# A change to a kernel

A Trainium2 kernel in raw Bass. Each change is traced through the code before it is run; then its result is given, and at the end why.

## The inputs

From the reference program:

~~~python
D_MODEL = 2048
BATCH = 1
SEQ = 256
DEPTH = 1
CHUNK = 64
Q_BLOCK = 128
HEAD_DIM = 128
N_HEADS = 4
BRANCH_W = N_HEADS * HEAD_DIM
N_BRANCH = 3
LEFT_CHUNKS = 8
BAND = (LEFT_CHUNKS + 1) * CHUNK
MAX_REL = 128
N_REL = 2 * MAX_REL + 1
QKVG_COLS = N_BRANCH * 4 * BRANCH_W
IN_COLS = QKVG_COLS + N_HEADS + N_BRANCH * D_MODEL
EPS = 1e-6
NEG = -1e30
CTX_LEN = 256
GRID_W = 64
N_DIR = 2
MIX_WIDTH = D_MODEL
GLA_HEADS = 4
GLA_WIDTH = MIX_WIDTH // 2
GLA_DV = GLA_WIDTH // GLA_HEADS
GLA_DK = GLA_DV // 2
GLA_LR = 16
GLA_NORMALIZER = 16.0
MLSTM_HEADS = 4
MLSTM_WIDTH = MIX_WIDTH - GLA_WIDTH
MLSTM_DV = MLSTM_WIDTH // MLSTM_HEADS
MLSTM_DK = MLSTM_DV // 2
D_FF = 128 * ((8 * D_MODEL // 3 + 127) // 128)
CONV_K = 3
PROJ_SIZES = (GLA_HEADS * GLA_DK, GLA_HEADS * GLA_DK, GLA_WIDTH, GLA_WIDTH, GLA_LR,
              MLSTM_HEADS * MLSTM_DK, MLSTM_HEADS * MLSTM_DK, MLSTM_WIDTH, MLSTM_WIDTH,
              N_DIR * 2 * MLSTM_HEADS)
PROJ_WIDTH = sum(PROJ_SIZES)
def setup_inputs(seed=0):
    out = dict(first_inputs(seed))
    for name, value in second_inputs(seed + 1).items():
        if name != "x":
            out[name + "_2"] = value
    return out
def setup_inputs(seed=0):
    import zlib
    import numpy as np
    out = dict(_drawn_inputs(seed))
    spreads = {}
    factors = {'norm_g': 5.242,
     'b_f': 51.096,
     'b_gate': 8.0,
     'qk_norm_g': 8.0,
     'b_mod_2': 18.256,
     'gla_g_norm_2': 26.152,
     'mlstm_g_norm_2': 200.0,
     'conv_b_2': 64.0,
     'ctx_2': 4.028,
     'c_ctx_2': 3.323,
     'g_norm1_2': 6.475,
     'g_norm2_2': 8.0,
     'gla_w_lr_2': 3.074,
     'gla_b_lr_2': 8.0}
    for name, (base, spread) in spreads.items():
        noise = np.random.default_rng([zlib.crc32(name.encode()), seed]).standard_normal(out[name].shape)
        drawn = base * np.exp(spread * noise) if base else spread * noise
        out[name] = __import__('jax').numpy.asarray(drawn.astype(out[name].dtype))
    for name, factor in factors.items():
        out[name] = (out[name] * factor).astype(out[name].dtype)
    return out
~~~

## The kernel

This version passes the check below. Parts that the changes do not touch are left out, as marked.

~~~python
import concourse.bass as bass
from concourse import mybir
import numpy as np
F32 = mybir.dt.float32
F32R = mybir.dt.float32r
ALU = mybir.AluOpType
ACT = mybir.ActivationFunctionType
AX_X = mybir.AxisListType.X
P = 128
T = 256
RT = T // P
D = 2048
KC = D // P
NBLK = 512
UK = 2
SLOTS = 4
BU = KC // UK
HD = 128
HEADS = 4
BW = HEADS * HD
# ... lines 21 to 28 left out
GDV = 256
NORMALIZER = 16.0
DC = D // NBLK
U_QKVG = 0
UPU = BW // P // UK
PAIR = BU + UPU
U_GATE0 = U_QKVG + 12 * BU
U_UP0 = U_GATE0 + DC * BU
U_PAIRS = U_UP0 + DC * UPU
U_OUT = U_PAIRS + 2 * DC * PAIR
U_CTX = U_OUT + DC * BU
U_X = U_CTX + 6 * BU
U_OUT2 = U_X + 12 * BU
# ... lines 42 to 47 left out
def constants():
    t = np.arange(P)
    row, col = t[:, None], t[None, :]
# ... lines 51 to 73 left out
    order, at, parts = {}, 0, []
# ... lines 75 to 80 left out
def level_constants():
    t = np.arange(P)
    row, col = t[:, None], t[None, :]
# ... lines 84 to 99 left out
LSUM, LPAIR = level_constants()
LEVELS = 8
# ... lines 102 to 108 stand in the diff
class Count:
    def __init__(self, eng, sem):
# ... lines 111 to 117 left out
def build(nc, a):
    base = (nc.sbuf_base + 31) // 32 * 32
    def at(name, shape, dtype, kb):
        return nc.alloc_sbuf_tensor_at(name, shape, dtype, offset=base + int(kb * KB))
# ... lines 122 to 124 left out
    a_hi = at("a_hi", [P, KC, T], F32R, 48)
    a_lo = at("a_lo", [P, KC, T], F32R, 64)
# ... lines 127 to 130 left out
    x_sb = at("x_sb", [P, RT, D], F32, 113.5)
# ... lines 132 to 150 left out
    gbias = at("gbias", [P, 1], F32, 206.5)
    stat = at("stat", [P, 64], F32, 206.625)
    vec = at("vec", [P, 160], F32, 207)
    merged = br[0]
# ... lines 155 to 158 left out
    ctx_sb = at("ctx_sb", [P, RT, D], F32, 129.5)
    mvr = at("mvr", [P, 2, P], F32, 153.5)
    mvb = at("mvb", [32, P], F32, 154.5)
    zparts = at("zparts", [P, T], F32, 197.5)
    xres = at("xres", [P, RT, D], F32, 161.5)
# ... lines 164 to 167 left out
    xm = at("xm", [P, RT, 4 * NBLK], F32, 153.5)
    xg = at("xg", [P, RT, 4 * NBLK], F32, 169.5)
# ... lines 170 to 180 left out
    sx = at("sx", [P, 12, 32], F32, 204.5)
    gates = at("gates", [P, RT, D], F32, 153.5)
    state = at("state", [P, 2, HEADS, GDV], F32, 129.5)
    gqT = at("gqT", [P, 2, T], F32, 137.5)
# ... lines 185 to 190 stand in the diff
    rk = at("rk", [P, 4, P], F32, 201.5)
    sc = at("sc", [P, 3, P], F32, 203.5)
# ... lines 193 to 214 left out
    pA, pB, pC, pD = (ps[:, i] for i in range(4))
    ident = C("ident")
# ... lines 217 to 222 left out
    def S(name):
        if name not in sems:
            sems[name] = nc.alloc_semaphore(name)
        return sems[name]
# ... lines 227 to 229 left out
    mod_used, mod_evac, mod_out = S("mod_used"), S("mod_evac"), S("mod_out")
# ... lines 231 to 233 left out
    evac_act, evac_dve = S("evac_act"), S("evac_dve")
    w_in = a["w_in"].rearrange("o (j p) c -> p (o j) c", p=P)
    w_up = a["w_up"].rearrange("o n (j p) c -> p (o n j) c", p=P)
    w_out = a["w_out"].rearrange("o (j p) c -> p (o j) c", p=P)
    w_mod = a["w_mod_2"].rearrange("o (j p) c -> p (o j) c", p=P)
    w_in2 = a["w_in_2"].rearrange("o (j p) c -> p (o j) c", p=P)
    w_out2 = a["w_out_2"].rearrange("o (j p) c -> p (o j) c", p=P)
# ... lines 241 to 248 left out
    def _(sp):
        def unit(q, slot, src):
            if not (isinstance(q, int) and q == 0):
                sp.wait_ge(lo_done, 4 * q + slot + 1 - SLOTS)
            sp.dma_start(raw[:, slot, 0:src.shape[1], 0:src.shape[2]], src).then_inc(raw_in[slot], 16)
        def mod_unit(m, i):
            if not (isinstance(m, int) and 2 * m + i // SLOTS == 0):
                sp.wait_ge(mod_used, BU * m + i + 1 - SLOTS)
            sp.dma_start(mraw[:, i % SLOTS], w_mod[:, UK * i:UK * i + UK, bass.ds(m * NBLK, NBLK)]).then_inc(mod_in[i % SLOTS], 16)
        def units(w, q, col, first=0, count=BU, row=0, mod=None):
            for i in range(count):
                s = first + i
                unit(q + s // SLOTS, s % SLOTS, w[:, row + UK * i:row + UK * i + UK, bass.ds(col, NBLK)])
                if mod:
                    mod(i)
        def every_other(m, half):
            return lambda i: mod_unit(m, 4 * half + i // 2) if i % 2 else None
# ... lines 266 to 283 left out
        units(w_in, 2, NBLK, mod=every_other(0, 1))
# ... lines 285 to 290 left out
        for g in range(DC):
            if g:
                sp.wait_ge(used, U_GATE0 + BU * (g - 1) + 1)
            sp.dma_start(brow[:, :], bg[:, g * NBLK:(g + 1) * NBLK]).then_inc(brow_in, 16)
# ... lines 295 to 299 left out
        with sp.Fori(0, DC) as c:
            for j in range(2):
                sp.wait_ge(used, U_PAIRS + 2 * PAIR * c + (1 if j else 1 - PAIR))
                sp.dma_start(brow[:, :], bg[:, bass.ds((j + 1) * D + c * NBLK, NBLK)]).then_inc(brow_in, 16)
# ... lines 304 to 317 stand in the diff
                sp.wait_ge(lo_done, 4 * q + i + 1 - SLOTS)
                dst = raw[:, slot, :, 0:2 * n].rearrange("p k (s c) -> p k s c", s=2)
                for s in range(2):
                    sp.dma_start(dst[:, :, s], w_up2[:, UK * i:UK * i + UK, s, bass.ds(f, n)]).then_inc(raw_in[slot], 16)
# ... lines 322 to 331 left out
        for n in range(4):
            sp.wait_ge(S("out_done"), n + 1)
            rt, cols = n // 2, slice(n % 2 * D // 2, (n % 2 + 1) * D // 2)
# ... lines 335 to 337 left out
    def _(pool):
        def mod_store(lo, hi):
            with pool.Fori(lo, hi) as m:
                pool.wait_ge(mod_evac, m + 1)
                for g in range(4):
                    pool.dma_start(mod_d[g, :, bass.ds(m * NBLK, NBLK)], mrow[32 * g:32 * g + 2, :]).then_inc(mod_out, 16)
                pool.wait_ge(mod_out, 64 * (m + 1))
# ... lines 345 to 347 left out
        for r in range(2):
            for v in range(2):
                for g in range(4):
                    at_row = 64 * v + 16 * g
                    pool.dma_start(mvr[at_row:at_row + 16, r], mod_d[g, r, v * D:(v + 1) * D].rearrange("(j p) -> j p", p=P)).then_inc(S("mvr_in"), 16)
        pool.dma_start(mvb[:, :], a["b_mod_2"][0, 0:2 * D].rearrange("(j p) -> j p", p=P)).then_inc(S("mvr_in"), 16)
        pool.wait_ge(S("tr_ps"), TR("merged"))
        pool.dma_start(ctx_sb[:], a["ctx_2"].rearrange("o (r p) d -> p (o r) d", p=P)).then_inc(S("ctx_in"), 16)
        pool.dma_start(wsm[:, :, 0:LR], w_in2[:, :, GLR:GLR + LR]).then_inc(S("wsm_in"), 16)
        pool.dma_start(wsm[:, :, LR:2 * LR], w_in2[:, :, MG:MG + LR]).then_inc(S("wsm_in"), 16)
# ... lines 358 to 370 stand in the diff
        pool.dma_start(xres[:], x1_d).then_inc(S("xres_in2"), 16)
        for v in range(2):
            for g in range(4):
                at_row = 64 * v + 16 * g
                pool.dma_start(mvr[at_row:at_row + 16, 0], mod_d[g, 0, (3 + v) * D:(4 + v) * D].rearrange("(j p) -> j p", p=P)).then_inc(S("mvr_in2"), 16)
        pool.dma_start(mvb[:, :], a["b_mod_2"][0, 3 * D:5 * D].rearrange("(j p) -> j p", p=P)).then_inc(S("mvr_in2"), 16)
        wrows = a["conv_w_2"].rearrange("o y x (f p) -> (o y x f) p", p=P)
        n = 9 * FCH
        for t in range(4):
# ... lines 380 to 386 stand in the diff
        pool.wait_ge(used, U_DOWN)
        pool.dma_start(x2_sb[:], x2_d).then_inc(S("x2_in"), 16)
# ... lines 389 to 393 left out
    def _(act):
        me = Count(act, S("act_own"))
# ... lines 396 to 410 left out
        def exp_ln_rsqrt(ss, n, mean_of, out):
            me(act.activation(out, ss, ACT.Ln, scale=1.0 / mean_of, bias=gbias[:, 0:1]))
            return act.activation(out, out, ACT.Exp, scale=-0.5)
        def turned(use, g):
# ... lines 415 to 417 left out
        def head(r, h, i):
            hh = HEADS * r + h
            src = br[r % 2]
# ... lines 421 to 453 left out
        for rt in range(RT):
# ... lines 455 to 462 left out
        def plain_block(B, dst, q0, hooks=None):
# ... lines 464 to 526 left out
        for cb in range(6):
# ... lines 528 to 535 left out
            dst = cm if cb < 3 else cg
# ... lines 537 to 540 left out
        def step(s):
            if s == 13:
                act.wait_ge(S("m_pre"), 1)
                for d in range(2):
                    ins = act.activation(sp8[:, :, d], pre[:, :, d, 1], ACT.Abs)
                me(ins)
                me(act.activation(sx[:, 2], sx[:, 2], ACT.Exp, scale=-1.0))
                act.activation(sx[:, 2], sx[:, 2], ACT.Ln, bias=1.0).then_inc(S("m_sp"), 1)
            if s == 20:
                act.wait_ge(S("m_FM"), 1)
                act.activation(sx[:, 6, 0:16], sx[:, 5, 0:16], ACT.Exp, scale=-1.0).then_inc(S("m_em"), 1)
            if 22 <= s < 30:
                n = s - 22
                act.wait_ge(S("g_dec"), n + 1)
                if n >= 2:
                    act.wait_ge(S("g_la"), n - 1)
                log_sigmoid_part(spd[:, n % 2], ps[:, n % 2]).then_inc(S("g_sp"), 1)
            if 30 <= s < 34:
                m = s - 30
                act.wait_ge(S("g_w"), m + 1)
# ... lines 561 to 588 stand in the diff
            turn[0] += 1
            return ps[:, (turn[0] - 1) % 2]
        def gla_consume(k):
            gc, j = k // 2, k % 2
            h, c = gc // 4, gc % 4
            if j == 0 and gc and c % 2 == 0:
                act.activation(sc[:, 2], take()[:, 0:P], ACT.Copy).then_inc(S("g_free"), 1)
            if k == 32:
                return
            if j == 0 and c == 0:
                bank = take()
                if h:
                    act.wait_ge(S("g_mult"), 8 * h)
                act.activation(gqT[:, 0], bank[:, 0:T], ACT.Copy, scale=SCALE)
                act.activation(gqT[:, 1], bank[:, T:2 * T], ACT.Copy).then_inc(S("g_free"), 1)
            if j == 0:
                bank = take()
                if gc >= 2:
                    act.wait_ge(S("g_o"), gc - 1)
                act.activation(cr[:, c % 2], bank[:, 0:P], ACT.Exp)
                act.activation(fq[:, gc % 2], bank[:, P:2 * P], ACT.Exp).then_inc(S("g_free"), 1)
            bank = take()
            if k >= 2:
                act.wait_ge(S("g_sc"), k - 1)
            act.activation(ek[:, k % 2].rearrange("p l t -> p (l t)"), bank, ACT.Exp).then_inc(S("g_free"), 1)
        for xb in range(12):
            for i in range(2, 10):
# ... lines 616 to 640 stand in the diff
                n = 8 * c + i - 8
                if 0 <= n < DC:
                    act.wait_ge(S("gt_ps"), n + 1)
                    act.activation(gtb[:, n * NBLK:(n + 1) * NBLK], pC, ACT.Copy, scale=-1.0).then_inc(S("gt_in"), 1)
# ... lines 645 to 647 left out
        def ffn_hook(b, i, par, start, finish, nf=2):
# ... lines 649 to 654 left out
            if i == 6 and start:
                act.wait_ge(S("f_T"), b)
                src = pA[:, 0:start * T].rearrange("p (f y x) -> p f y x", f=start, y=4)
# ... lines 658 to 678 left out
        first = me.n
# ... lines 680 to 706 left out
    def _(dve):
        me = Count(dve, S("dve_own"))
# ... lines 709 to 714 left out
        def newton(ss, r, mean_of, t):
            me(dve.tensor_scalar(t, ss, 1.0 / mean_of, EPS, ALU.mult, ALU.add))
            me(dve.tensor_tensor(t, t, r, ALU.mult))
            me(dve.tensor_tensor(t, t, r, ALU.mult))
            me(dve.tensor_scalar(t, t, -0.5, 1.5, ALU.mult, ALU.add))
            me(dve.tensor_tensor(r, r, t, ALU.mult))
        def turned(use, g, scale=None, bias=None):
# ... lines 722 to 804 left out
        def mod_copy(m):
            dve.wait_ge(mod_used, BU * (m + 1))
            if not (isinstance(m, int) and m == 0):
                dve.wait_ge(mod_out, 64 * m)
            dve.tensor_copy(mrow[:, :], pD).then_inc(mod_evac, 1)
# ... lines 810 to 840 left out
        for seg in range(4):
            for b in range(4):
                B = 4 * seg + b
# ... lines 844 to 855 left out
        for c in range(DC):
            splits(U_UP0 // SLOTS, UPU * c + 2, UPU * c + 4)
            dve.wait_ge(used, U_UP0 + UPU * (c + 1))
            cols = slice(c * NBLK, (c + 1) * NBLK)
            dve.tensor_tensor(merged[:, :, cols], gemm_ps[:, (B_UP0 + c) % 2], xn[:, :, cols], ALU.mult).then_inc(evac_dve, 1)
        first = me.n
# ... lines 862 to 873 left out
        def mod_vectors(bank, cols, g, bias):
# ... lines 875 to 880 left out
            me(dve.scalar_tensor_tensor(out=s, in0=s, scalar=1.0, in1=g, op0=ALU.add, op1=ALU.mult))
        def modulation_vectors():
            dve.wait_ge(S("mv_ps"), 1)
            for r in range(2):
# ... lines 885 to 891 stand in the diff
            for i in range(2, 10):
                if c == 0:
                    turned("merged", i - 2)
                splits(U_OUT // SLOTS + 2 * c, i, i + 1)
# ... lines 896 to 899 left out
                if c == DC - 1:
                    turned("ctx", i - 2, vec[:, 108:124], vec[:, 92:108])
                    turned_rest("ctx", i - 2)
            dve.wait_ge(used, U_OUT + BU * (c + 1))
            if c == 0:
# ... lines 905 to 910 stand in the diff
        def small_parts(n):
# ... lines 912 to 917 left out
        for cb in range(6):
            for i in range(2, 10):
# ... lines 920 to 925 left out
                if cb == 1 and i == 5:
                    small_sums(0)
# ... lines 928 to 934 stand in the diff
        G8, FM = t8(4), t8(5, 2)
        bc = lambda ap, n: ap.rearrange("p (o t) -> p o t", o=1).to_broadcast([P, n, P])
        def step(s):
            if s == 10:
                small_parts(1)
            if s == 12:
                small_sums(1)
                dve.wait_ge(S("wsm_in"), 48)
                dve.tensor_tensor(pre_all.rearrange("p (t c) -> p t c", t=4), sm[:, :, LR:2 * LR],
                                  sx[:, 11:12, 0:LR].to_broadcast([P, 4, LR]), ALU.add).then_inc(S("m_pre"), 1)
# ... lines 945 to 977 left out
            if 23 <= s < 31:
# ... lines 979 to 981 left out
                dst = y[:, t, 2 * BW + d * BW:2 * BW + (d + 1) * BW] if t < 2 else la[:, t - 2, d]
                dve.scalar_tensor_tensor(out=dst, in0=ps[:, n % 2], scalar=0.0, in1=spd[:, n % 2],
                                         op0=ALU.min, op1=ALU.subtract).then_inc(S("g_la"), 1)
            if 31 <= s < 35:
                m = s - 31
# ... lines 987 to 999 stand in the diff
                    M = pC[:, d * T:(d + 1) * T]
                    for n, (t, lo, hi) in enumerate(tiles[d]):
                        at0 = 2 * P * n
# ... lines 1003 to 1010 stand in the diff
                        at0 = 2 * P * n
                        dst = mpT[:, at0:at0 + hi - lo]
                        ins = dve.tensor_tensor(dst, qk[:, t * T + lo:t * T + hi], dst, ALU.mult)
                    me(ins)
                    a0, a1 = ((4, 6), (5, 6))[d]
                    for q in (a0, a1):
# ... lines 1017 to 1023 stand in the diff
                    for d in range(2):
                        ins = dve.tensor_tensor(sx[:, 7, 4 + 2 * d:6 + 2 * d], sx[:, 7, 2 * d:2 * d + 2], em[:, :, d, h], ALU.max)
                    me(ins)
                    me(dve.reciprocal(sx[:, 10, 0:4], sx[:, 7, 4:8]))
                    for d in range(2):
                        for rt in range(RT):
                            dst = y[:, rt, D // 2 + h * GDV:D // 2 + (h + 1) * GDV]
                            src = (pD, pA)[d][:, rt * GDV:(rt + 1) * GDV]
                            r = sx[:, 10, 2 * d + rt:2 * d + rt + 1]
                            if d == 0:
                                ins = dve.tensor_scalar(dst, src, r, None, ALU.mult)
                            else:
                                ins = dve.scalar_tensor_tensor(out=dst, in0=src, scalar=r, in1=dst, op0=ALU.mult, op1=ALU.add)
# ... lines 1037 to 1049 stand in the diff
            h, c = gc // 4, gc % 4
            d, rt = c // 2, c % 2
            base_turn = 15 * h + (1, 4, 8, 11)[c]
            q, kk = gqT[:, 0, rt * P:(rt + 1) * P], gqT[:, 1, rt * P:(rt + 1) * P]
            if j == 0:
                dve.wait_ge(S("g_free"), base_turn + 1)
                dve.tensor_tensor(cr[:, rt], cr[:, rt], q if d != rt else kk, ALU.mult)
                dve.tensor_tensor(fq[:, gc % 2], fq[:, gc % 2], q, ALU.mult).then_inc(S("g_f"), 1)
            dve.wait_ge(S("g_free"), base_turn + 2 + j)
            if k:
                dve.wait_ge(S("g_sc"), k)
            dve.tensor_tensor(rk[:], ek[:, k % 2], bc(kk, 4), ALU.mult)
            dve.tensor_tensor(ek[:, k % 2], ek[:, k % 2], bc(q, 4), ALU.mult).then_inc(S("g_mult"), 1)
        def gla_mask(k):
            gc, j = k // 2, k % 2
            d = gc % 4 // 2
            if k == 0:
                dve.wait_ge(S("lsum_in"), 32)
            dve.wait_ge(S("g_sc"), k + 1)
            if k:
                dve.wait_ge(S("g_mask"), k)
            dve.tensor_tensor(masked[:], pC.rearrange("p (l t) -> p l t", l=4), lpair[:, d, 4 * j:4 * j + 4],
                              ALU.mult).then_inc(S("g_masked"), 1)
            dve.wait_ge(S("g_masked"), k + 1)
            if gc and j == 0:
                dve.wait_ge(S("g_o"), gc)
            ins = dve.tensor_reduce(sc[:, j], masked[:].rearrange("p l t -> p t l"), AX_X, ALU.add)
            if j:
                me(ins)
                ins = dve.tensor_tensor(sc[:, 0], sc[:, 0], sc[:, 1], ALU.add)
            ins.then_inc(S("g_mask"), 1)
        for xb in range(12):
            for i in range(2, 10):
# ... lines 1083 to 1100 stand in the diff
                    turned("y", i - 2, vec[:, 0:16])
# ... lines 1102 to 1108 stand in the diff
            dve.wait_ge(S("gt_in"), c + 1)
            if c == 0:
                dve.wait_ge(S("xres_in2"), 16)
            dve.wait_ge(used, U_OUT2 + BU * (c + 1))
            cols = slice(c * NBLK, (c + 1) * NBLK)
            for rt in range(RT):
# ... lines 1115 to 1121 stand in the diff
        diagonals()
        def ffn_hook(b, i, par, start, finish):
            if i == 4 and finish:
                dve.wait_ge(S("f_sil"), b - 1)
                dve.tensor_tensor(fv[:, 0:finish], sil[:, 0:finish], pB[:, 0:finish * T].rearrange("p (f t) -> p f t", f=finish),
                                  ALU.mult).then_inc(S("f_fv"), 1)
# ... lines 1128 to 1145 left out
        def ffn_block(b, par, start=2, finish=2):
            for i in range(2, 10):
                first = isinstance(b, int) and b == 0
# ... lines 1149 to 1158 left out
        first = me.n
# ... lines 1160 to 1186 left out
        for rt in range(RT):
            for half in range(2):
                cols = slice(half * D // 2, (half + 1) * D // 2)
# ... lines 1190 to 1192 left out
    def _(pe):
        def product(u0, slot0, bank, hi, lo, units, chunk0=0, opened=False, after=None, chunks=None, n=NBLK,
                    halfway=None, turning=None, turned=None,
                    turning_next=None):
            if turning:
                turned = turning[0]
# ... lines 1199 to 1228 left out
        def mod_unit(m, i):
            if i == 0:
                if not (isinstance(m, int) and m == 0):
                    pe.wait_ge(mod_evac, m)
            pe.wait_ge(mod_in[i % SLOTS], 16 * (2 * m + i // SLOTS + 1))
            for kk in range(UK):
                k = UK * i + kk
                g = k % 4
                mm = pe.matmul(pD[32 * g:32 * g + 32, :], cs[:, k], mraw[:, i % SLOTS, kk],
                               start=(k < 4), stop=(k >= KC - 4), skip_group_check=True)
            mm.then_inc(mod_used, 1)
# ... lines 1240 to 1254 stand in the diff
                        mm = pe.transpose(out, part, ident)
            mm.then_inc(S("tr_ps"), 1)
# ... lines 1257 to 1268 left out
        def head(r, h, u):
            hh = HEADS * r + h
            src = br[r % 2]
# ... lines 1272 to 1352 left out
        for seg in range(4):
            for b in range(4):
                B = 4 * seg + b
                if B >= 2:
                    pe.wait_ge(evac_act, B - 1)
# ... lines 1358 to 1360 left out
                def after(u):
                    if seg:
                        head(seg - 1, b, u)
                    else:
# ... lines 1365 to 1371 stand in the diff
            if c < 2:
                pe.wait_ge(evac_act, B - 1)
# ... lines 1374 to 1377 left out
        with pe.Fori(0, DC) as c:
            for j in range(2):
                u0 = U_PAIRS + 2 * PAIR * c + PAIR * j
                pe.wait_ge(brow_in, 16 * (DC + 2 * c + j + 1))
                pe.wait_ge(evac_act, 16 + 2 * c + j)
# ... lines 1383 to 1385 left out
                product(u0 + BU, PAIR * j + BU, 1, ys_hi, ys_lo, UPU, chunk0=4 * (j + 1))
        pe.wait_ge(evac_dve, 12)
# ... lines 1388 to 1393 stand in the diff
                        pe.transpose(pC[:, r * P:(r + 1) * P], mvr[:, r], ident)
# ... lines 1395 to 1402 stand in the diff
            else:
                pe.wait_ge(S("sm_in"), n)
# ... lines 1405 to 1408 left out
        for cb in range(6):
            if cb < 2:
                pe.wait_ge(evac_dve, 15 + cb)
# ... lines 1412 to 1418 stand in the diff
                    small_stack(0)
# ... lines 1420 to 1426 stand in the diff
            if s == 7:
                small_product(1)
# ... lines 1429 to 1465 left out
            if 28 <= s < 32:
# ... lines 1467 to 1472 left out
                terms = {(0, 0): (("suf_ex", 0), ("all", 1)), (1, 0): (("suf_ex", 1),),
                         (0, 1): (("pre_ex", 0),), (1, 1): (("all", 0), ("pre_ex", 1))}[t, d]
# ... lines 1475 to 1482 stand in the diff
                    else:
                        pe.wait_ge(evac_act, 30 + 4)
# ... lines 1485 to 1490 left out
                if u == 2:
# ... lines 1492 to 1494 left out
                        pe.matmul(ps[:, t // 2, t % 2 * T:(t % 2 + 1) * T], mkT[:, t * P:(t + 1) * P], mqT[:, :], start=True, stop=True)
                    for d in range(2):
# ... lines 1497 to 1509 stand in the diff
                        out = ps[:, 2 * d + h // 2, h % 2 * GDV:(h % 2 + 1) * GDV]
                        for t in range(RT):
# ... lines 1512 to 1524 stand in the diff
            v = [cm[:, 0, BW:], cm[:, 1, BW:], xm[:, 0, 2 * BW:], xm[:, 1, 2 * BW:]]
            for rt in range(RT):
# ... lines 1527 to 1536 left out
        pe_turn = [0]
# ... lines 1538 to 1542 left out
        def gla_fill(k):
            gc, j = k // 2, k % 2
            h, c = gc // 4, gc % 4
            d, rt = c // 2, c % 2
            if j == 0 and gc and c % 2 == 0:
                dp = (gc - 1) % 4 // 2
                pe.wait_ge(S("g_f"), gc)
                pe.matmul(give()[:, 0:P], cr[:, dp], cr[:, 1 - dp], start=True, stop=True).then_inc(S("g_ps"), 1)
            if k == 32:
                return
# ... lines 1553 to 1559 stand in the diff
                    mm = pe.transpose(bank[:, T + t * P:T + (t + 1) * P], xg[:, t, BW + h * HD:BW + (h + 1) * HD], ident)
# ... lines 1561 to 1576 left out
        def gla_score(k):
            pe.wait_ge(S("g_mult"), k + 1)
            if k:
                pe.wait_ge(S("g_masked"), k)
            for l in range(4):
                mm = pe.matmul(pC[:, l * P:(l + 1) * P], rk[:, l], ek[:, k % 2, l], start=True, stop=True)
            mm.then_inc(S("g_sc"), 1)
        def gla_out(gc):
            h, c = gc // 4, gc % 4
            d, rt = c // 2, c % 2
# ... lines 1587 to 1592 stand in the diff
            pe.matmul(out(rt), fq[:, gc % 2], state[:, d, h], start=(c == 0), stop=False, **kw)
            mm = pe.matmul(out(rt), sc[:, 0], v(rt), start=False, stop=False, **kw)
            if rt == 1:
                pe.wait_ge(S("g_free"), 15 * h + (7 if d == 0 else 14) + 1)
                mm = pe.matmul(out(1 - d), sc[:, 2], v(d), start=False, stop=(d == 1), **kw)
            mm.then_inc(S("g_o"), 1)
        numb, denb = (pD, pA), pC
        for xb in range(12):
            pe.wait_ge(evac_act, 30 + xb - 1)
# ... lines 1602 to 1639 stand in the diff
            mm = pe.transpose(pC[:, t * P:t * P + k], cwr[0:k, t], ident[0:k, 0:k])
        mm.then_inc(S("cw_ps"), 1)
        pe.wait_ge(S("diag_set"), 4)
        def turn_u(b, par, nf):
            pe.wait_ge(evac_act, 42 + b)
# ... lines 1645 to 1652 left out
        def ffn_block(b, par, turned=2, n=NBLK):
            if isinstance(b, int) and b < 2:
                pe.wait_ge(evac_dve, 19 + b)
# ... lines 1656 to 1662 stand in the diff
        with pe.Fori(0, 9) as n:
# ... lines 1664 to 1668 left out
        for c in range(DC):
            if c < 2:
                pe.wait_ge(evac_act, 63 + c)
            else:
                pe.wait_ge(evac_dve, 20 + c - 1)
            def after(u):
# ... lines 1675 to 1711 left out
~~~

## The check

Each version is built for the chip and then run in the instruction-level simulator with its race detector on. The run must end, and the outputs must be finite and agree with the reference within bounds. A version can fail by a data race, a semaphore race, a deadlock, NaN or inf, wrong values, a read of memory that it has not written, or a refusal by the build. The simulator fills memory that was never written with NaN and refuses most reads of bytes that still belong to an earlier tile.

## Change 1, to the kernel above

~~~diff
--- before.py
+++ after.py
@@ -102,7 +102,7 @@
 KB = 1024
 GQ, GK, GV, GG, GLR, MQ, MK, MV, MO, MG = 0, 512, 1024, 2048, 3072, 3088, 3600, 4112, 5136, 6160
 CTX_COLS = (MK, MV, MV + NBLK, GK, GV, GV + NBLK)
-X_COLS = (MQ, MK, MV, MV + NBLK, GQ, GK, GV, GV + NBLK, GG, GG + NBLK, MO, MO + NBLK)
+X_COLS = (MQ, MK, MV, MV + NBLK, GQ, GK, GV, GV + NBLK, MO, MO + NBLK, GG, GG + NBLK)
 LR = 16
 MODS = 24
 MODC = 6 * D
@@ -185,6 +185,7 @@
     cr = at("cr", [P, RT, P], F32, 139.5)
     fq = at("fq", [P, 2, P], F32, 140.5)
     lsum = at("lsum", [P, 2, LEVELS, P], F32, 141.5)
+    hsq = at("hsq", [P, RT, GDV], F32, 151.5)
     lpair = at("lpair", [P, 2, LEVELS, P], BF16, 149.5)
     masked = at("masked", [P, 4, P], F32, 185.5)
     ek = at("ek", [P, 2, 4, P], F32, 197.5)
@@ -304,14 +305,18 @@
                 q = U_PAIRS // SLOTS + 2 * PAIR // SLOTS * c
                 units(w_in, q, GATE0 + (j + 1) * D + c * NBLK, PAIR * j, mod=every_other(8 + c, j))
                 units(w_up, q, c * NBLK, PAIR * j + BU, UPU, row=4 * (j + 1))
-        with sp.Fori(0, DC) as c:
-            units(w_out, U_OUT // SLOTS + 2 * c, c * NBLK)
+        for c in range(DC):
+            units(w_out, U_OUT // SLOTS + 2 * c, c * NBLK, mod=every_other(12 + c // 2, c % 2))
         for i, col in enumerate(CTX_COLS):
-            units(w_in2, U_CTX // SLOTS + 2 * i, col, mod=lambda u: mod_unit(12 + i, u))
+            units(w_in2, U_CTX // SLOTS + 2 * i, col, mod=lambda u: mod_unit(14 + i, u))
         for i, col in enumerate(X_COLS):
-            units(w_in2, U_X // SLOTS + 2 * i, col, mod=every_other(18 + i // 2, i % 2) if i < 4 else None)
-        with sp.Fori(0, DC) as c:
-            units(w_out2, U_OUT2 // SLOTS + 2 * c, c * NBLK, mod=lambda u: mod_unit(20 + c, u))
+            units(w_in2, U_X // SLOTS + 2 * i, col, mod=every_other(20 + i // 2, i % 2) if i < 4 else None)
+        for c in range(DC):
+            for i in range(BU):
+                row = UK * ((i + BU // 2) % BU)
+                unit(U_OUT2 // SLOTS + 2 * c + i // SLOTS, i % SLOTS, w_out2[:, row:row + UK, c * NBLK:(c + 1) * NBLK])
+                if c >= 2:
+                    mod_unit(20 + c, i)
         def ffn_units(q, f, n):
             for i in range(BU):
                 slot = i % SLOTS
@@ -358,13 +363,14 @@
         pool.dma_start(sx[:, 11, 0:LR], a["mlstm_b_gate_2"].rearrange("o d g h -> o (d g h)")[0].partition_broadcast(P)).then_inc(S("wsm_in"), 16)
         pool.dma_start(wlr[0:LR], a["gla_w_lr_2"].rearrange("o d r k -> r (o d) k")).then_inc(S("wlr_in"), 16)
         pool.dma_start(wlr[LR:LR + 1], a["gla_b_lr_2"]).then_inc(S("wlr_in"), 16)
+        mod_store(12, 14)
         pool.wait_ge(evac_dve, 16)
         pool.dma_start(x1_d, xres[:]).then_inc(S("x1_out"), 16)
-        mod_store(12, 20)
+        mod_store(14, 22)
         pool.wait_ge(S("g_state"), 2)
         pool.dma_start(lsum[:], a["lsum"].rearrange("p (d l t) -> p d l t", d=2, l=LEVELS)).then_inc(S("lsum_in"), 16)
         pool.dma_start(lpair[:], a["lpair"].rearrange("p (d l t) -> p d l t", d=2, l=LEVELS)).then_inc(S("lsum_in"), 16)
-        pool.wait_ge(S("y_done"), 1)
+        pool.wait_ge(S("y_ready"), 2 * HEADS)
         pool.wait_ge(S("x1_out"), 16)
         pool.dma_start(gtr[0:4], mod_d[:, 0, 2 * D:3 * D]).then_inc(S("gtr_in"), 16)
         pool.dma_start(gtr[4:5], a["b_mod_2"][:, 2 * D:3 * D]).then_inc(S("gtr_in"), 16)
@@ -380,7 +386,7 @@
             k = min(P, n - P * t)
             pool.dma_start(cwr[0:k, t], wrows[P * t:P * t + k, :]).then_inc(S("cw_in"), 16)
         pool.dma_start(cwr[n - 3 * P:n - 3 * P + FCH, 3], a["conv_b_2"].rearrange("o (f p) -> (o f) p", p=P)).then_inc(S("cw_in"), 16)
-        mod_store(20, 24)
+        mod_store(22, 24)
         pool.wait_ge(evac_dve, 20)
         pool.dma_start(x2_d, xres[:]).then_inc(S("x2_out"), 16)
         pool.wait_ge(S("x2_out"), 16)
@@ -561,28 +567,44 @@
                 if m >= 2:
                     act.wait_ge(S("g_kend"), m - 1)
                 act.activation(kexp[m % 2][:, :], (pC, pA)[m % 2], ACT.Exp).then_inc(S("g_kexp"), 1)
-            if 34 <= s < 66:
-                h, i = (s - 34) // 8, (s - 34) % 8 + 2
+            if 34 <= s < 62:
+                h, i = (s - 34) // 7, (s - 34) % 7 + 2
                 if i == 2:
                     act.wait_ge(S("m_T"), h + 1)
                     act.activation(mkT[:, :], pA, ACT.Copy, scale=SCALE).then_inc(S("m_kT"), 1)
                 if i in (5, 7):
                     act.wait_ge(S("m_arg"), 2 * h + (i == 7) + 1)
                     act.activation(mpT[:, :], mpT[:, :], ACT.Exp, scale=-1.0).then_inc(S("m_exp"), 1)
-                if i == 9:
+                if i == 8:
                     act.wait_ge(S("m_num"), 2 * h + 2)
                     act.activation(sx[:, 7, 0:4], pC[:, 0:4], ACT.Abs).then_inc(S("m_den"), 1)
-            if s == 66:
+            if s == 62:
                 act.wait_ge(S("g_S"), 1)
                 act.activation(state[:, 0].rearrange("p h v -> p (h v)"), ps[:, 0:2].rearrange("p a b -> p (a b)"),
                                ACT.Copy).then_inc(S("g_state"), 1)
-            if 68 <= s <= 100:
-                gla_consume(s - 68)
-            if s >= 77 and (s - 77) % 8 == 0:
-                h = (s - 77) // 8
+            if 64 <= s <= 96:
+                gla_consume(s - 64)
+            if 66 <= s < 70:
+                act.wait_ge(S("m_y"), HEADS)
+                head_squares(HEADS + s - 66)
+                if s == 69:
+                    m = lambda row: sx[:, row, 0:16].rearrange("p (r g) -> p r g", r=RT)[:, :, HEADS:]
+                    exp_ln_rsqrt(m(8), 8, GDV, m(9)).then_inc(S("y_rs_m"), 1)
+            if 74 <= s <= 98 and (s - 74) % 8 == 0:
+                h = (s - 74) // 8
+                act.wait_ge(S("g_y"), h + 1)
+                head_squares(h)
+                m = lambda row: sx[:, row, 0:16].rearrange("p (r g) -> p r g", r=RT)[:, :, h]
+                exp_ln_rsqrt(m(8), 2, GDV, m(9)).then_inc(S("y_rs"), 1)
+            if 73 <= s <= 97 and (s - 73) % 8 == 0:
+                h = (s - 73) // 8
                 act.wait_ge(S("g_o"), 4 * h + 4)
                 act.activation(y[:, :, h * GDV:(h + 1) * GDV], pD.rearrange("p (r v) -> p r v", r=RT),
                                ACT.Copy).then_inc(S("g_y"), 1)
+        def head_squares(g):
+            for rt in range(RT):
+                me(act.activation(hsq[:, rt], y[:, rt, g * GDV:(g + 1) * GDV], ACT.Square,
+                                  accum_out=sx[:, 8, 8 * rt + g:8 * rt + g + 1]))
         turn = [0]
         def take():
             act.wait_ge(S("g_ps"), turn[0] + 1)
@@ -616,25 +638,19 @@
                 splits(U_X // SLOTS + 2 * xb, i, i + 1)
                 step(8 * xb + i)
             act.wait_ge(used, U_X + BU * (xb + 1))
-            dst = (xm, xg, gates)[xb // 4][:, :, xb % 4 * NBLK:(xb % 4 + 1) * NBLK]
+            at_col = ((xb + 2) % 4 if xb >= 8 else xb % 4) * NBLK
+            dst = (xm, xg, gates)[xb // 4][:, :, at_col:at_col + NBLK]
             if xb == 0:
                 act.wait_ge(S("x1_out"), 16)
             act.activation(dst, gemm_ps[:, (B_X + xb) % 2],
-                           ACT.Copy if xb < 8 else ACT.Silu if xb < 10 else ACT.Sigmoid).then_inc(evac_act, 1)
-        for s in range(98, 103):
-            step(s)
-        act.wait_ge(S("m_y"), HEADS)
-        me(act.activation(stat[:, 40:41], gbias[:, 0:1], ACT.Copy))
-        for rt in range(RT):
-            for g in range(8):
-                act.activation(xg[:, rt, g * GDV:(g + 1) * GDV], y[:, rt, g * GDV:(g + 1) * GDV], ACT.Square, accum_out=sx[:, 8, 8 * rt + g:8 * rt + g + 1])
-        me(act.activation(stat[:, 40:41], gbias[:, 0:1], ACT.Copy))
-        exp_ln_rsqrt(sx[:, 8, 0:16], 16, GDV, sx[:, 9, 0:16]).then_inc(S("y_rs"), 1)
+                           ACT.Copy if xb < 8 else ACT.Sigmoid if xb < 10 else ACT.Silu).then_inc(evac_act, 1)
         for c in range(DC):
             for i in range(2, 10):
                 if c == 0:
                     turned("y", i - 2)
                 splits(U_OUT2 // SLOTS + 2 * c, i, i + 1)
+                if c == 0:
+                    step(96 + i)
                 if c and i == 5:
                     act.wait_ge(evac_dve, 16 + c)
                     squares_of(c - 1, xres, lambda rt: y[:, rt, (c - 1) * NBLK:c * NBLK])
@@ -885,7 +901,8 @@
                 mod_vectors(pC[:, r * P:(r + 1) * P], 60 + 32 * r, vec[:, 16:32], pC[:, 2 * P:2 * P + 32])
             for j in range(2):
                 for kc in range(4):
-                    dve.tensor_copy(vec[:, 8 * j + 2 * kc:8 * j + 2 * kc + 2], vec[:, 56 + 2 * j:58 + 2 * j])
+                    at_col = 8 * (1 - j) + 2 * kc
+                    dve.tensor_copy(vec[:, at_col:at_col + 2], vec[:, 56 + 2 * j:58 + 2 * j])
             me(dve.engine_nop())
             dve.engine_nop().then_inc(S("mv_done"), 1)
         for c in range(DC):
@@ -905,6 +922,8 @@
                 dve.wait_ge(S("xres_in"), 16)
             xs = xres[:, :, c * NBLK:(c + 1) * NBLK]
             dve.tensor_tensor(xs, gemm_ps[:, c % 2], xs, ALU.add).then_inc(evac_dve, 1)
+            if c % 2:
+                mod_copy(12 + c // 2)
             if c == 0:
                 dve.wait_ge(S("n_rs"), 2)
                 diagonals()
@@ -928,7 +947,7 @@
                 if cb == 2 and i == 4:
                     dve.wait_ge(S("n_rs"), 3)
                     diagonals()
-            mod_copy(12 + cb)
+            mod_copy(14 + cb)
         pre_all = sx[:, 0:2].rearrange("p a b -> p (a b)")
         pre = pre_all.rearrange("p (t d g h) -> p t d g h", t=4, d=2, g=2)
         t8 = lambda row, t=4: sx[:, row, 0:8 * t].rearrange("p (t d h) -> p t d h", t=t, d=2)
@@ -987,13 +1006,13 @@
                 t, d = m // 2, m % 2
                 dve.wait_ge(S("g_kexp"), m + 1)
                 dve.tensor_tensor(y[:, t, d * BW:(d + 1) * BW], kexp[m % 2][:, :], cg[:, t, 0:BW], ALU.mult).then_inc(S("g_kend"), 1)
-            if 34 <= s < 66:
-                h, i = (s - 34) // 8, (s - 34) % 8 + 2
+            if 34 <= s < 62:
+                h, i = (s - 34) // 7, (s - 34) % 7 + 2
                 if i == 2:
                     dve.wait_ge(S("m_T"), h + 1)
                     dve.tensor_copy(mqT[:, :], pB[:, 0:T]).then_inc(S("m_qT"), 1)
-                if i in (4, 7):
-                    d = i == 7
+                if i in (4, 6):
+                    d = i == 6
                     dve.wait_ge(S("m_QK"), h + 1)
                     if h or d:
                         dve.wait_ge(S("m_num"), 2 * h + d)
@@ -1003,8 +1022,8 @@
                         ins = dve.tensor_scalar(mpT[:, at0:at0 + hi - lo], M[:, lo:hi], G8[:, t, d, h:h + 1], 0.0,
                                                 ALU.subtract, ALU.max)
                     ins.then_inc(S("m_arg"), 1)
-                if i in (5, 8):
-                    d = i == 8
+                if i in (5, 7):
+                    d = i == 7
                     dve.wait_ge(S("m_exp"), 2 * h + d + 1)
                     qk = ps[:, 0:2].rearrange("p a b -> p (a b)")
                     for n, (t, lo, hi) in enumerate(tiles[d]):
@@ -1017,7 +1036,7 @@
                         dst = mpT[:, q * P:(q + 1) * P]
                         ins = dve.tensor_tensor(dst, dst, C("le" if d else "ge"), ALU.mult)
                     ins.then_inc(S("m_s"), 1)
-                if i == 9:
+                if i == 8:
                     dve.wait_ge(S("m_den"), h + 1)
                     dve.wait_ge(S("m_em"), 1)
                     em = t8(6, 2)
@@ -1037,13 +1056,35 @@
                         if d == 0:
                             me(ins)
                     ins.then_inc(S("m_y"), 1)
-            if s == 66:
+            if s == 62:
                 dve.wait_ge(S("g_S"), 1)
                 dve.tensor_copy(state[:, 1].rearrange("p h v -> p (h v)"), ps[:, 2:4].rearrange("p a b -> p (a b)")).then_inc(S("g_state"), 1)
-            if 69 <= s < 101:
-                gla_mult(s - 69)
-            if 70 <= s < 102:
-                gla_mask(s - 70)
+            if 65 <= s < 97:
+                gla_mult(s - 65)
+            if 66 <= s < 98:
+                gla_mask(s - 66)
+            if s == 72:
+                dve.wait_ge(S("y_rs_m"), 1)
+                head_norms(slice(HEADS, 2 * HEADS))
+            if 84 <= s < 88:
+                if s == 84:
+                    dve.wait_ge(evac_act, 40)
+                gated(HEADS + s - 84)
+            if s in (92, 93, 98, 100):
+                h = (92, 93, 98, 100).index(s)
+                dve.wait_ge(S("y_rs"), h + 1)
+                head_norms(slice(h, h + 1))
+                dve.wait_ge(evac_act, 41 + h // 2)
+                gated(h)
+        def head_norms(g):
+            m = lambda row: sx[:, row, 0:16].rearrange("p (r g) -> p r g", r=RT)[:, :, g]
+            newton(m(8), m(9), GDV, m(10))
+        def gated(g):
+            cols = slice(g * GDV, (g + 1) * GDV)
+            for rt in range(RT):
+                ins = dve.scalar_tensor_tensor(out=y[:, rt, cols], in0=y[:, rt, cols], scalar=sx[:, 9, 8 * rt + g:8 * rt + g + 1],
+                                               in1=gates[:, rt, cols], op0=ALU.mult, op1=ALU.mult)
+            ins.then_inc(S("y_ready"), 1)
         tiles = (((0, 0, T), (1, 0, T), (2, 0, T), (3, P, T)), ((0, 0, T), (1, 0, T), (3, 0, T), (2, 0, P)))
         def gla_mult(k):
             gc, j = k // 2, k % 2
@@ -1083,18 +1124,7 @@
                 splits(U_X // SLOTS + 2 * xb, i, i + 1)
                 step(8 * xb + i)
             if xb in (1, 3):
-                mod_copy(18 + xb // 2)
-        for s in range(98, 103):
-            step(s)
-        dve.wait_ge(S("y_rs"), 1)
-        newton(sx[:, 8, 0:16], sx[:, 9, 0:16], GDV, sx[:, 10, 0:16])
-        dve.wait_ge(evac_act, 42)
-        for rt in range(RT):
-            for g in range(8):
-                cols = slice(g * GDV, (g + 1) * GDV)
-                ins = dve.scalar_tensor_tensor(out=y[:, rt, cols], in0=y[:, rt, cols], scalar=sx[:, 9, 8 * rt + g:8 * rt + g + 1],
-                                               in1=gates[:, rt, cols], op0=ALU.mult, op1=ALU.mult)
-        ins.then_inc(S("y_done"), 1)
+                mod_copy(20 + xb // 2)
         for c in range(DC):
             for i in range(2, 10):
                 if c == 0:
@@ -1102,7 +1132,8 @@
                 splits(U_OUT2 // SLOTS + 2 * c, i, i + 1)
                 if c == 0:
                     turned_rest("y", i - 2)
-                if c == 0 and i == 6:
+                    step(96 + i)
+                if c == 1 and i == 7:
                     dve.wait_ge(S("mv_ps"), 2)
                     mod_vectors(pC[:, 0:P], 124, vec[:, 32:48], pC[:, P:P + 32])
                     dve.engine_nop().then_inc(S("mv_done"), 1)
@@ -1115,7 +1146,8 @@
                 ins = dve.tensor_tensor(sg[:, rt], gemm_ps[:, c % 2, rt], gtb[:, cols], ALU.mult)
             me(ins)
             dve.tensor_tensor(xres[:, :, cols], xres[:, :, cols], sg[:], ALU.add).then_inc(evac_dve, 1)
-            mod_copy(20 + c)
+            if c >= 2:
+                mod_copy(20 + c)
         dve.wait_ge(S("cw_ps"), 1)
         dve.tensor_copy(cw[:, :], pC[:, 0:10 * FCH]).then_inc(S("gp_zero"), 1)
         dve.wait_ge(S("n_rs"), 4)
@@ -1240,15 +1272,20 @@
         def every_other(m, half, u):
             if u % 2:
                 mod_unit(m, 4 * half + u // 2)
-        def turn(use, src, scaled, g):
+        def turn(use, src, scaled, first, g):
             G = BU * tr_use[use] + g
             if G >= 2:
                 pe.wait_ge(S("tr_val"), G - 1)
+            if use == "y":
+                pe.wait_ge(S("y_ready"), g + 1)
+                if g < 2:
+                    pe.wait_ge(S("g_free"), pe_turn[0])
             for k in range(UK):
                 for rt in range(RT):
                     kc = UK * g + k
                     out = ps[:, g % 2, k * T + rt * P:k * T + (rt + 1) * P]
-                    part = src[:, rt, kc * P:(kc + 1) * P]
+                    from_col = (kc + first) % KC * P
+                    part = src[:, rt, from_col:from_col + P]
                     if scaled:
                         mm = pe.matmul(out, part, diag[:, rt], start=True, stop=True)
                     else:
@@ -1365,7 +1402,7 @@
                         forget_gates(B, u)
                     every_other(B // 2, B % 2, u)
                 product(BU * B, 0, B % 2, a_hi, a_lo, BU, opened=(seg == 3), after=after,
-                        turning=("x", x_sb, True) if B == 0 else None)
+                        turning=("x", x_sb, True, 0) if B == 0 else None)
         pe.wait_ge(S("h_ylo"), NBR * HEADS)
         for c in range(DC):
             B = B_UP0 + c
@@ -1388,6 +1425,7 @@
         for c in range(DC):
             pe.wait_ge(evac_dve, 12 + c - 1 if c else 12)
             def after(u):
+                every_other(12 + c // 2, c % 2, u)
                 if (c, u) == (2, 3):
                     pe.wait_ge(S("mvr_in"), 272)
                     for r in range(2):
@@ -1395,8 +1433,8 @@
                     pe.transpose(pC[:, 2 * P:2 * P + 32], mvb[:, :], ident[0:32, 0:32]).then_inc(S("mv_ps"), 1)
                 if (c, u) == (2, 7):
                     pe.wait_ge(S("diag_set"), 2)
-            product(U_OUT + BU * c, 0, c % 2, a_hi, a_lo, BU, turning=("merged", merged, False) if c == 0 else None,
-                    after=after, turning_next=("ctx", ctx_sb, True) if c == DC - 1 else None)
+            product(U_OUT + BU * c, 0, c % 2, a_hi, a_lo, BU, turning=("merged", merged, False, 0) if c == 0 else None,
+                    after=after, turning_next=("ctx", ctx_sb, True, 0) if c == DC - 1 else None)
         def small_product(n):
             if n == 0:
                 pe.wait_ge(S("wsm_in"), 48)
@@ -1412,7 +1450,7 @@
             else:
                 pe.wait_ge(evac_act, 24 + cb - 1)
             def after(u):
-                mod_unit(12 + cb, u)
+                mod_unit(14 + cb, u)
                 if (cb, u) == (0, 7):
                     small_product(0)
                 if (cb, u) == (1, 1):
@@ -1420,7 +1458,7 @@
                 if (cb, u) == (4, 7):
                     pe.wait_ge(S("diag_set"), 3)
             product(U_CTX + BU * cb, 0, (B_CTX + cb) % 2, a_hi, a_lo, BU, after=after,
-                    turned="ctx" if cb == 0 else None, turning_next=("x1", xres, True) if cb == 5 else None)
+                    turned="ctx" if cb == 0 else None, turning_next=("x1", xres, True, 0) if cb == 5 else None)
         LF = sx[:, 3].rearrange("p (t d h) -> p t d h", t=4, d=2)
         LAc = lambda t, d: y[:, t, 2 * BW + d * BW:2 * BW + (d + 1) * BW]
         def step(s):
@@ -1475,8 +1513,8 @@
                 for n, (name, t2) in enumerate(terms):
                     mm = pe.matmul(bank, MT[name], LAc(t2, d), start=(n == 0), stop=(n == len(terms) - 1))
                 mm.then_inc(S("g_w"), 1)
-            if 32 <= s < 64:
-                h, u = (s - 32) // 8, (s - 32) % 8
+            if 32 <= s < 60:
+                h, u = (s - 32) // 7, (s - 32) % 7
                 if u == 0:
                     if h:
                         pe.wait_ge(S("m_y"), h)
@@ -1497,13 +1535,13 @@
                         r = 4 * d + h
                         mm = pe.matmul(pC[:, d * T:(d + 1) * T], C("sel", 8, r * P, P), mrows[:, d], start=True, stop=True)
                     mm.then_inc(S("m_QK"), 1)
-                if u in (4, 7):
-                    d = u == 7
+                if u in (4, 6):
+                    d = u == 6
                     if h == 0 and d == 0:
-                        pe.wait_ge(mod_evac, 20)
+                        pe.wait_ge(mod_evac, 22)
                     pe.wait_ge(S("m_s"), 2 * h + d + 1)
                     num(h, int(d))
-            if s == 64:
+            if s == 60:
                 pe.wait_ge(S("m_y"), HEADS)
                 for d in range(2):
                     for h in range(HEADS):
@@ -1512,13 +1550,13 @@
                             mm = pe.matmul(out, y[:, t, d * BW + h * HD:d * BW + (h + 1) * HD], cg[:, t, BW + h * GDV:BW + (h + 1) * GDV],
                                            start=(t == 0), stop=(t == 1))
                 mm.then_inc(S("g_S"), 1)
-            if 66 <= s <= 98:
-                gla_fill(s - 66)
+            if 62 <= s <= 94:
+                gla_fill(s - 62)
         def half_step(s):
-            if 68 <= s < 100:
-                gla_score(s - 68)
-            if s >= 70 and s % 2 == 0 and (s - 70) // 2 < 16:
-                gla_out((s - 70) // 2)
+            if 64 <= s < 96:
+                gla_score(s - 64)
+            if 66 <= s < 98 and s % 2 == 0:
+                gla_out((s - 66) // 2)
         MT = {n: C(n) for n in ("pre_in", "suf_in", "pre_ex", "suf_ex", "all")}
         tiles = (((0, 0, T), (1, 0, T), (2, 0, T), (3, P, T)), ((0, 0, T), (1, 0, T), (3, 0, T), (2, 0, P)))
         def num(h, d):
@@ -1553,7 +1591,7 @@
             if j == 0 and c == 0:
                 if h == 0:
                     pe.wait_ge(S("g_state"), 2)
-                    pe.wait_ge(evac_act, 30 + 8)
+                    pe.wait_ge(evac_act, 30 + 6)
                 bank = give()
                 for t in range(RT):
                     pe.transpose(bank[:, t * P:(t + 1) * P], xg[:, t, h * HD:(h + 1) * HD], ident)
@@ -1587,6 +1625,8 @@
             v = lambda t: xg[:, t, 2 * BW + h * GDV:2 * BW + (h + 1) * GDV]
             out = lambda t: pD[:, t * GDV:(t + 1) * GDV]
             kw = dict(skip_group_check=True)
+            if gc == 0:
+                pe.wait_ge(evac_act, 30 + 8)
             pe.wait_ge(S("g_mask"), 2 * gc + 2)
             if c == 0 and h:
                 pe.wait_ge(S("g_y"), h)
@@ -1602,38 +1642,37 @@
             def after(u):
                 step(8 * xb + u)
                 if xb < 4:
-                    every_other(18 + xb // 2, xb % 2, u)
+                    every_other(20 + xb // 2, xb % 2, u)
             product(U_X + BU * xb, 0, (B_X + xb) % 2, a_hi, a_lo, BU, after=after,
                     turned="x1" if xb == 0 else None,
                     halfway=(lambda u: half_step(8 * xb + u)) if xb >= 8 else None)
-        for s in range(96, 102):
-            half_step(s)
-            step(s)
-        pe.wait_ge(S("y_done"), 1)
-        def second_vectors(u):
-            if u == 2:
-                pe.wait_ge(S("mvr_in2"), 144)
-                pe.transpose(pC[:, 0:P], mvr[:, 0], ident)
-                pe.transpose(pC[:, P:P + 32], mvb[:, :], ident[0:32, 0:32]).then_inc(S("mv_ps"), 1)
-            if u >= 4:
-                n = u - 4
+        def second_vectors(s):
+            if 6 <= s < 10:
+                n = s - 6
                 if n == 0:
-                    pe.wait_ge(S("mv_done"), 2)
+                    pe.wait_ge(S("g_masked"), 32)
                     pe.wait_ge(S("gtr_in"), 32)
                 else:
                     pe.wait_ge(S("gt_in"), n)
                 pe.matmul(pC, C("neg_all", 5), gtr[:, n * NBLK:(n + 1) * NBLK], start=True, stop=True).then_inc(S("gt_ps"), 1)
+            if s == 12:
+                pe.wait_ge(S("gt_in"), DC)
+                pe.wait_ge(S("mvr_in2"), 144)
+                pe.transpose(pC[:, 0:P], mvr[:, 0], ident)
+                pe.transpose(pC[:, P:P + 32], mvb[:, :], ident[0:32, 0:32]).then_inc(S("mv_ps"), 1)
+        half_step_last = lambda u: half_step(8 * 12 + u)
         for c in range(DC):
             if c < 2:
                 pe.wait_ge(evac_act, 41 + c)
             else:
                 pe.wait_ge(evac_dve, 16 + c - 1)
             def after(u):
-                mod_unit(20 + c, u)
-                if c == 0:
-                    second_vectors(u)
-            product(U_OUT2 + BU * c, 0, c % 2, a_hi, a_lo, BU, after=after, turning=("y", y, False) if c == 0 else None)
-        pe.wait_ge(S("gt_in"), DC)
+                if c >= 2:
+                    mod_unit(20 + c, u)
+                second_vectors(BU * c + u)
+            product(U_OUT2 + BU * c, 0, c % 2, a_hi, a_lo, BU, after=after,
+                    halfway=half_step_last if c == 0 else None, turning=("y", y, False, KC // 2) if c == 0 else None)
+        pe.wait_ge(S("mv_done"), 2)
         pe.wait_ge(S("cw_in"), 80)
         for t in range(4):
             k = (P, P, P, 10 * FCH - 3 * P)[t]
@@ -1656,7 +1695,7 @@
             else:
                 pe.wait_ge(evac_act, 42 + b - 1)
             product(U_FFN + BU * b, 0, par, a_hi, a_lo, BU, n=n,
-                    turning=("x2", xres, True) if isinstance(b, int) and b == 0 else None,
+                    turning=("x2", xres, True, 0) if isinstance(b, int) and b == 0 else None,
                     after=lambda u: turn_u(b, par, turned) if u == 3 and turned else None)
         ffn_block(0, 0, 0)
         ffn_block(1, 1)
~~~

### Trace

1. Hunks in order.
- `X_COLS`: MO moves before GG.
- New `hsq` at 151.5 KB.
- SP: mod units 12 and 13 move into the w_out loop, 14 to 19 into ctx, 20 and 21 into X, 22 and 23 into w_out2, whose rows rotate by half.
- Pool: the `mod_store` ranges move, and `y_done` becomes `y_ready` ≥ 8.
- ACT: mLSTM steps shrink from 8 to 7 per head, GLA starts at s=64, and `head_squares` writes `hsq` and `sx[:, 8]`. The gates land at rotated columns and the tail becomes `step(96 + i)`.
- DVE: `vec` halves swap, `mod_copy` renumbers, and per-head `head_norms` and `gated` are added.
- PE: `turn` gains `first` and `y_ready` waits, steps shift, `gla_out` waits on evac 38, and `second_vectors` is rescheduled on pC.

2. Mod unit counts. DVE copies m = 12, 13 at odd c of the w_out loop, 14..19 in ctx, 20, 21 at xb 1 and 3, and 22, 23 at c = 2, 3. The PE issues `every_other(12 + c // 2, c % 2, u)`, then 14+cb, 20+xb//2 and 20+c for c≥2. SP uses the same sequence. PE's `pe.wait_ge(mod_evac, 22)` before `num` writes pD thus covers m = 0..21. Pool stores 12..14, 14..22 and 22..24 without a gap. This closes.

3. Gate columns. xb = 8, 9 (MO) give `at_col` (10%4)·512 = 1024 and 1536. xb = 10, 11 (GG) give 0 and 512. MO takes Sigmoid and GG Silu, as before the swap. `gated(4..7)` reads gates columns 1024..2047 after `evac_act` 40, that is xb 9 done. `gated(0)` and `gated(1)` use columns 0..511 after 41, and heads 2 and 3 use 42. This closes.

4. Rotation of y. `turn` with `first=8` reads chunk (kc+8)%16, so g=0 reads chunks 8 and 9, head 4. W rows begin at UK·4 = chunk 8. g=4 reads chunks 0 and 1, head 0, behind `y_ready` 5. The ready order is 4, 5, 6, 7, 0, 1, 2, 3, which matches. `vec` is swapped to match: the half at 0..7 receives `vec[:, 58:60]` copies and the half at 8..15 `vec[:, 56:58]`.

5. mLSTM at 7 steps per head. At h=0 DVE's arg tasks are at i=4 and 6, exp-multiply at 5 and 7, finish at 8; PE `num` is at u=4 and 6. ACT's exp stays at i in (5, 7) with `m_arg` 2h+1 and 2h+2. DVE's second product at i=7 waits `m_exp` 2h+2, issued by ACT at its i=7, which needs `m_arg` from DVE i=6. ACT i=8 needs `m_num` 2h+2 from PE u=6, which needs `m_s` from DVE i=7. The chain advances with no return edge.

6. Does `hsq` have memory of its own? `hsq = at("hsq", [P, RT, GDV], F32, 151.5)` takes 2·256·4 = 2048 bytes, spanning 151.5 to 153.5 KB. `lsum` starts at 141.5 and takes 2·8·128·4 = 8192 bytes, to 149.5. `lpair = at("lpair", [P, 2, LEVELS, P], BF16, 149.5)` holds 2·8·128 = 2048 elements of 2 bytes, 4096 bytes, spanning 149.5 to 153.5. The plane `lpair[:, 1]` starts 2048 bytes in, at 151.5. So `hsq` covers exactly the plane d=1. The definition of `BF16` is in a part left out; a 2-byte type is what its name states.

7. Are the two lifetimes apart? Pool loads `lpair` after `g_state` 2, at s=62. DVE reads it in `gla_mask(k)`: `lpair[:, d, 4 * j:4 * j + 4]` with `d = gc % 4 // 2`. The first d=1 reads are gc=2, k=4..7, at s=70..73; the next are k=12..15 at s=78..81; the last are k=28..31, to s=97. ACT writes `hsq` in `head_squares` at s=66..69 and at s=74, 82, 90, 98. The lifetimes interleave.

8. Does a semaphore order them nonetheless? Take the read at k=4, s=70. DVE waits `g_sc` ≥ 5, which PE gives after `g_mult` 5, which DVE gives after `g_free` from ACT's `gla_consume(4)`. ACT runs that at s=68, ahead of `head_squares(6)` in the same step and `head_squares(7)` at s=69. Those Square writes therefore follow the release on which the read depends. The only signal after them, `y_rs_m` at s=69, is awaited by DVE at s=72; in that step `gla_mask(6)` precedes the wait. So the masks k=4 and 5 read `lpair[:, 1]` while nothing orders ACT's writes to the same bytes. In the other direction, `head_squares(6)` waits only for `m_y` and its own `me` counts, and nothing makes ACT wait for DVE's k=4 read. ScalarE and VectorE are separate engines; the Trainium skill's architecture page says they synchronise only through semaphores. This is a two-way unordered write and read.

9. What follows in values? The `head_squares(4)` and `(5)` writes at s=66 and 67 come before the release of k=4, so the masks are already overwritten with fp32 squares read as bf16 halves. Nothing reloads `lpair`. The GLA scores of the reverse direction would be wrong, and some low halves may decode as NaN. That lies behind the race in order.

10. Is the PE's tail able to move? ACT's `step(97)` at xb=11, i=9 waits `g_o` 16, which comes from `gla_out(15)` in `half_step(96)`, now called through `halfway` at u=0 of the OUT2 block. ACT reaches `turned("y", 0)` only after that step. Whether `product` calls `halfway` before it first needs the turned chunk stands in the omitted body of `product`, so a stall there is possible but not decided. It would come some 27 steps after the overlap is touched.

11. pC in the tail. `second_vectors` at s=6 waits `g_masked` 32, so the last mask read of pC is past. Each further matmul waits `gt_in` n, and the transpose at s=12 waits `gt_in` 4. `mv_done` 2 guards the later cw transposes. This closes.

12. Weighing: the overlap of `hsq` with `lpair[:, 1]` is fixed by the printed offsets, and the accesses at s=68..71 lack any ordering on every schedule. The corrupted masks and the possible stall come after it. The forecast is a data race between ACT's Square output and DVE's mask read.

Verdict before the run: it fails with a data race (chance of passing: 5 in 100).

### Result

The version read memory that it had not written, or went out of bounds.

~~~text
RuntimeError: Attempt to read data for sbuf tensor lpair_112 (id: 69) accessed memory that's potentially conflicting with
  - hsq_111 (line 121, 
~~~

## Trying a fix

Steps 6 to 9 found this fault: `lpair_112` is `lpair`, whose d=1 plane from 151.5 KB is covered by `hsq_111`; the message is cut after line 121. Squares need scratch dead when written: `xm` columns for mLSTM heads, and each finished GLA head's own values in `xg`.

~~~diff
--- before.py
+++ after.py
@@ -186,5 +186,4 @@
     fq = at("fq", [P, 2, P], F32, 140.5)
     lsum = at("lsum", [P, 2, LEVELS, P], F32, 141.5)
-    hsq = at("hsq", [P, RT, GDV], F32, 151.5)
     lpair = at("lpair", [P, 2, LEVELS, P], BF16, 149.5)
     masked = at("masked", [P, 4, P], F32, 185.5)
@@ -603,6 +602,8 @@
                                ACT.Copy).then_inc(S("g_y"), 1)
         def head_squares(g):
+            at_col = 2 * BW + g * GDV
+            scratch = xg[:, :, at_col:at_col + GDV] if g < HEADS else xm[:, :, 0:GDV]
             for rt in range(RT):
-                me(act.activation(hsq[:, rt], y[:, rt, g * GDV:(g + 1) * GDV], ACT.Square,
+                me(act.activation(scratch[:, rt], y[:, rt, g * GDV:(g + 1) * GDV], ACT.Square,
                                   accum_out=sx[:, 8, 8 * rt + g:8 * rt + g + 1]))
         turn = [0]
~~~

`m_y` 4 ends the reads of `xm` before s=66, and ACT itself overwrites those columns with gates later. `g_o` 4h+4 ends the reads of head h's values before `g_y`, hence before its squares. No new semaphore count or space is needed. The tail is the main risk: ACT's `step(97)` waits for `gla_out(15)`, which may sit behind a chunk ACT has yet to turn, so a hidden deadlock is about as likely as a pass. Chance of passing: 48 in 100.

The patched version deadlocked.

~~~text
DeadlockException: Deadlock detected!
simulate(): machine quiescent with 16 timeline(s) still parked — deadlock:
  core 0 I-1343: parked on SemWait { wait: SyncWait { sync_type: semaphore, id: 113, ant_name: Some("lo_done"), wait_mode: sem_ge_imm, wait_value: Some(395), wait_reg: None }, receive_overhead_ns: 0 }
  core 0 I-14156: parked on SemWait { wait: SyncWait { sync_type: semaphore, id: 203, ant_name: Some("tr_lo"), wait_mode: sem_ge_imm, wait_value: Some(33), wait_reg: None }, receive_overhead_ns: 12 }
  core 0 I-16932: parked on DeviceAcquire { device: Engine { engine: Activation, component: WAIT_STAGE }, role: OTHER, parts: DeviceParts { mask: 65535, mode: 0 } }
  core 0 I-2094: parked on SemWait { wait: SyncWait { sync_type: semaphore, id: 136, ant_name: Some("y_ready"), wait_mode: sem_ge_imm, wait_value: Some(8), wait_reg: None }, receive_overhead_ns: 8 }
[cut]
~~~

### A second try, on top of the first

The `lpair`/`hsq` fault is gone; a deadlock that it hid now shows, the stall left open in step 10. The message is cut after four waits. `tr_lo` 33 is 8·4+1, likely chunk 0 of y's turn, the fifth use. PE likely waits for it inside `product` before calling `halfway`, where `half_step(96)` would issue `gla_out(15)`. Its `g_o` 16 is what ACT's `step(97)` awaits, ahead of `turned("y", 0)`, so chunk 0 never comes. Consequently SP waits for `lo_done` 395 (392 units precede OUT2) and Pool for `y_ready` 8. The line at fault passes `half_step_last` to the product. A repair can issue `gla_out(15)` before that product needs y; a call just ahead of the OUT2 loop does, since the other half steps are already behind it.

~~~diff
--- before.py
+++ after.py
@@ -1662,5 +1662,5 @@
                 pe.transpose(pC[:, 0:P], mvr[:, 0], ident)
                 pe.transpose(pC[:, P:P + 32], mvb[:, :], ident[0:32, 0:32]).then_inc(S("mv_ps"), 1)
-        half_step_last = lambda u: half_step(8 * 12 + u)
+        half_step(8 * 12)
         for c in range(DC):
             if c < 2:
@@ -1673,5 +1673,5 @@
                 second_vectors(BU * c + u)
             product(U_OUT2 + BU * c, 0, c % 2, a_hi, a_lo, BU, after=after,
-                    halfway=half_step_last if c == 0 else None, turning=("y", y, False, KC // 2) if c == 0 else None)
+                    turning=("y", y, False, KC // 2) if c == 0 else None)
         pe.wait_ge(S("mv_done"), 2)
         pe.wait_ge(S("cw_in"), 80)
~~~

`gla_out(15)` needs `g_mask` 32 and `g_free` 60. DVE gives the first in `step(97)` and ACT the second in `step(96)`, both before either waits on y's turn; the scores they need end in X block 11. ACT can then pass `g_o` 16 and turn y. No count changes, since only u=0 of the dropped hook did anything. Later waits on `y_ready` 8 and `gt_in` advance on the printed lines; an unseen race in the tail remains possible. Chance of passing: 74 in 100.

The patched version passed the check.

The run confirms both patches together: the new scratch ends the refused read, and `gla_out(15)` ahead of OUT2 ends the hang. The patched version was not run on a chip. It cures both faults and gives up only the overlap of that half step with the OUT2 product. The use count behind `tr_lo` 33 and the place of `halfway` inside `product` were guesses at left-out lines, and so in part was the claim that `m_y` 4 ends the reads of `xm`; the pass supports them.

## Why change 1 failed

Two rules decide the case. The first is the check's: most reads are refused when the bytes hold another tensor's data. Before the change the squares went to `xg`, in a tail after the GLA steps, so `lpair` was left alone.

The second is that an in-order engine must not wait for a result whose producer needs something that the engine issues later. Before the change the PE ran its last half steps outside any product, and waited for `y_done` before it turned y. The change moved `half_step(96)` into the product that consumes the turned chunks, while ACT still asked for its result before turning the first one.

A chip would be harmed by the first fault, by the printed offsets: nothing reloads `lpair`, so the reverse-direction masks would be squares read as 2-byte values (not run).

The trace in hindsight. The overlap was found in steps 6 and 7; the ranking in step 12 was wrong: "The forecast is a data race". Step 9 already held the deciding order: the squares at s=66 and 67 "come before the release of k=4". So a read of `lpair` bytes now owned by `hsq` occurs on every schedule. The check's stated refusal of such a read was never set beside that order. Step 8 claims too much. At s=70 DVE runs `gla_mult(5)` ahead of `gla_mask(4)`, and it waits for the `g_free` that `gla_consume(5)` gives at s=69, after `head_squares(6)`. In the same way `gla_mult(6)` puts `gla_mask(5)` after `head_squares(7)`. So `y_rs_m` is not the only signal after those writes, and step 12's "lack any ordering on every schedule" is false. Nor are `head_squares(7)` and `gla_mask(4)` unordered: DVE's split at s=70 waits for the `hi_done` that ACT's split at s=70 gives, after `head_squares(7)`, so no race between them stands before the refusal. Step 7 gives gc=2 for k=4..7; k=6 and 7 belong to gc=3, which also has d=1, so its conclusion stands.

Step 10 left its stall "possible but not decided". The first try's run decided it: the version hung there once the overlap was gone, and the patched version, with the half step ahead of the product, passed.

To carry over. When a new fixed-offset buffer shares bytes with a tensor that is loaded once and read later, compare byte ranges and lifetimes first. If some overwrite is ordered before a later read and nothing on the same bytes is unordered, forecast the refused read. When work moves inside a consumer, check that the consumer's own inputs do not wait for that work.
